# A change to a kernel

A Trainium2 kernel in raw Bass. Each change is traced through the code before it is run; then its result is given, and at the end why.

## The inputs

From the reference program:

~~~python
D_MODEL = 2048
BATCH = 1
SEQ = 256
DEPTH = 1
CHUNK = 64
EPS = 1e-6
POOL_WIDTH = 1024
POOL_WINDOWS = (2, 4, 8, 16)
N_POOL_GROUPS = 4
POOL_GROUP = POOL_WIDTH // N_POOL_GROUPS
N_Q_HEADS = 16
N_KV_HEADS = 4
HEAD_DIM = 64
ATTN_WIDTH = N_Q_HEADS * HEAD_DIM
KV_WIDTH = N_KV_HEADS * HEAD_DIM
WINDOW = 128
WINDOW_CHUNKS = WINDOW // CHUNK
CONV_WIDTH = 1024
CONV_KERNEL = 31
N_BRANCHES = 3
IN_SPLITS = (POOL_WIDTH, POOL_WIDTH, ATTN_WIDTH, KV_WIDTH, KV_WIDTH, ATTN_WIDTH,
             CONV_WIDTH, CONV_WIDTH, CONV_WIDTH, N_BRANCHES * D_MODEL)
IN_WIDTH = 2 * POOL_WIDTH + 2 * ATTN_WIDTH + 2 * KV_WIDTH + 3 * CONV_WIDTH + N_BRANCHES * D_MODEL
kernel_name = "hybrid_pool_swa_conformer_parallel"
_drawn_inputs = setup_inputs
def setup_inputs(seed: int = 0) -> dict:
    key = jax.random.key(seed)
    ks = jax.random.split(key, 20)
    f32 = jnp.float32
    def nrm(k, shape, scale):
        return jax.random.normal(k, shape, f32) * scale
    L, D = DEPTH, D_MODEL
    return {
        "x": nrm(ks[0], (BATCH, SEQ, D), 1.0),
        "c": nrm(ks[1], (BATCH, D), 1.0),
        "norm_g": 1.0 + nrm(ks[2], (L, D), 0.05),
        "w_ada": nrm(ks[3], (L, D, 3 * D), 0.5 * D ** -0.5),
        "b_ada": nrm(ks[4], (L, 3 * D), 0.01),
        "w_in": nrm(ks[5], (L, D, IN_WIDTH), D ** -0.5),
        "pool_w": nrm(ks[6], (L, N_POOL_GROUPS, POOL_GROUP, POOL_GROUP), POOL_GROUP ** -0.5),
        "pool_scale": 1.0 + nrm(ks[7], (L, POOL_WIDTH), 0.1),
        "attn_sink": nrm(ks[8], (L, N_Q_HEADS), 1.0),
        "conv_dw": nrm(ks[9], (L, CONV_KERNEL, CONV_WIDTH), CONV_KERNEL ** -0.5),
        "conv_dw_b": nrm(ks[10], (L, CONV_WIDTH), 0.01),
        "conv_ln_g": 1.0 + nrm(ks[11], (L, CONV_WIDTH), 0.05),
        "conv_ln_b": nrm(ks[12], (L, CONV_WIDTH), 0.01),
        "conv_pw": nrm(ks[13], (L, CONV_WIDTH, CONV_WIDTH), CONV_WIDTH ** -0.5),
        "w_branch_pool": nrm(ks[14], (L, POOL_WIDTH, D), POOL_WIDTH ** -0.5),
        "w_branch_attn": nrm(ks[15], (L, ATTN_WIDTH, D), ATTN_WIDTH ** -0.5),
        "w_branch_conv": nrm(ks[16], (L, CONV_WIDTH, D), CONV_WIDTH ** -0.5),
        "w_out": nrm(ks[17], (L, D, D), D ** -0.5),
        "final_g": 1.0 + nrm(ks[18], (D,), 0.05),
    }
def setup_inputs(seed=0):
    import zlib
    import numpy as np
    out = dict(_drawn_inputs(seed))
    spreads = {}
    factors = {'norm_g': 6.072,
     'b_ada': 8.0,
     'pool_scale': 5.814,
     'attn_sink': 8.0,
     'conv_dw_b': 64.0,
     'conv_ln_g': 49.522,
     'conv_ln_b': 200.0}
    for name, (base, spread) in spreads.items():
        noise = np.random.default_rng([zlib.crc32(name.encode()), seed]).standard_normal(out[name].shape)
        drawn = base * np.exp(spread * noise) if base else spread * noise
        out[name] = __import__('jax').numpy.asarray(drawn.astype(out[name].dtype))
    for name, factor in factors.items():
        out[name] = (out[name] * factor).astype(out[name].dtype)
    return out
~~~

## The kernel

This version passes the check below. Parts that the changes do not touch are left out, as marked.

~~~python
import concourse.bass as bass
from concourse import mybir
from contextlib import ExitStack
P = 128
D_MODEL, SEQ = 2048, 256
TH = SEQ // P
KT = D_MODEL // P
COLS = 512
PK = 4
RING = 4
EPS = 1e-6
BRANCH = 1024
BT = BRANCH // P
# ... lines 14 to 17 left out
WINDOWS = (2, 4, 8, 16)
PAD = 16
# ... lines 20 to 73 left out
def shifts(g):
    return sum(load[0] == "shift" for load in LOADS[:g + 1])
def raws(g):
    return g + 1 - shifts(g)
# ... lines 78 to 84 stand in the diff
    ALU = mybir.AluOpType
    ACT = mybir.ActivationFunctionType
    AX = mybir.AxisListType.X
    SHARE = 1280
    base = 16512
    KB = 1024
    def at(name, shape, dt, offset):
        return nc.alloc_sbuf_tensor_at(name, shape, dt, offset=base + offset)
    act_h = at("act_h", [P, KT, SEQ], F32R, 0)
# ... lines 94 to 96 left out
    raw = [at(f"raw{s}", [P, PK, COLS], F32, offset * KB) for s, offset in enumerate((96, 104, 112, 120, 128, 184))]
# ... lines 98 to 104 left out
    part = {name: at(f"part_{name}", [P, TH, COLS], F32, offset * KB)
            for name, offset in (("a1", 192), ("b1", 196), ("u0", 160), ("u1", 164), ("zp0", 140))}
    vec_rows = at("vec_rows", [P, P], F32, 192 * KB)
    tap_rows = at("tap_rows", [P, BRANCH], F32, 193 * KB)
    conv_slots = at("conv_slots", [P, BT + 2, SLOT], F32, 128 * KB)
    conv_low = at("conv_low", [P, BT + 2, SLOT], F32R, 128 * KB)
    conv_acc = conv_slots[:, 0:BT, 0:SEQ]
    ln_rstd = at("ln_rstd", [P, SEQ], F32, 140 * KB)
    ln_newton = at("ln_newton", [P, SEQ], F32, 141 * KB)
    squares = at("squares", [P, BT, SEQ], F32, 176 * KB)
    c_h = at("c_h", [P, BT, SEQ], F32R, 176 * KB)
    c_l = conv_low[:, 0:BT, 0:SEQ]
    glu_a = [at("glu_a0", [P, TH, COLS], F32, 184 * KB), part["a1"]]
    glu_b = at("glu_b", [P, TH, COLS], F32, 188 * KB)
# ... lines 119 to 127 stand in the diff
    probs_t = at("probs_t", [P, 2, COLS], F32, 156 * KB)
    zs_attn = at("zs_attn", [P, BT, SEQ], F32, 176 * KB)
    z_tok = at("z_tok", [P, TH, COLS], F32, 192 * KB)
# ... lines 131 to 137 stand in the diff
    y_l = at("y_l", [P, BT, SEQ], F32R, 152 * KB)
    merged = at("merged", [P, TH, D_MODEL], F32, 160 * KB)
    gate_sig = [at("gate_sig0", [P, TH, COLS], F32, 184 * KB), at("gate_sig1", [P, TH, COLS], F32, 188 * KB)]
    zs_conv = [at("zs_conv0", [P, TH, COLS], F32, 192 * KB), at("zs_conv1", [P, TH, COLS], F32, 196 * KB)]
# ... lines 142 to 148 left out
    taps = at("taps", [P, TAPS * BT], F32, 201 * KB + 384)
# ... lines 150 to 156 left out
    inv_count = at("inv_count", [P, 4, PAD], F32, 201 * KB + 4992)
# ... lines 158 to 176 left out
    with ctx:
# ... lines 178 to 182 left out
        pa = bank("side_a", [P, 2 * COLS])
        pb = bank("side_b", [P, 2 * COLS])
        pa_tok = pa[:, :].rearrange("p (h c) -> p h c", h=TH)
        pb_tok = pb[:, :].rearrange("p (h c) -> p h c", h=TH)
# ... lines 187 to 205 left out
        part_silu = sem("part_silu")
# ... lines 207 to 219 left out
        pool_mm, pool_z_used = sem("pool_mm"), sem("pool_z_used")
# ... lines 221 to 225 left out
        y_t, y_high, y_ready = sem("y_transposed"), sem("y_high"), sem("y_ready")
        merged_ready = sem("merged_ready")
        blocks_ready, blocks_stored = sem("blocks_ready"), sem("blocks_stored")
        turned = {name: sem(f"turned_{name}") for name in TURNS}
# ... lines 230 to 246 left out
        for j in range(2):
            SOURCE[f"u{j}"] = (w_in, COL_POOL_U + COLS * j)
            SOURCE[f"q{j}"] = (w_in, COL_Q + COLS * j)
            SOURCE[f"zp{j}"] = (w_in, COL_POOL_Z + COLS * j)
# ... lines 251 to 258 left out
        def freed(name):
            return acc_free[NUM[name] % 2], NUM[name] // 2 + 1
        def sums_of(name):
            return acc[NUM[name] % 2] if name in NUM else pa_tok
        PARTS = WIDTH - STAY
        part_banks = [pa[:, 0:COLS], pa[:, COLS:2 * COLS], pb[:, COLS:2 * COLS]]
        def part_turn(m, h):
            return 2 * (PARTS * (m // WIDTH) + m % WIDTH - STAY) + h
        def scale_columns(q):
            return pb[:, 1:1 + PK] if q else pb[:, COLS:COLS + PK]
# ... lines 269 to 272 left out
        def unit_pair(u):
            return u // 4
        def unit_heads(u):
# ... lines 276 to 281 stand in the diff
        def _(sp):
            sp.dma_start(c_in, a["c"][0].rearrange("(p k) -> p k", k=KT)).then_inc(c_loaded, 16)
            for g, (kind, q, i) in enumerate(LOADS):
# ... lines 285 to 319 left out
        def _(pool):
# ... lines 321 to 334 left out
            nc.gpsimd.iota(inv_count[:, 3, :], pattern=[[1, PAD]], base=1, channel_multiplier=0,
# ... lines 336 to 343 left out
            pool.dma_start(pool_w[:, :, :, :], a["pool_w"][0].rearrange("g (k p) n -> p g k n", p=P)
                           ).then_inc(pool_w_loaded, 16)
            nc.gpsimd.memset(conv_slots[:, 2:BT + 2, 0:TAPS - 1], 0.0)
            nc.gpsimd.memset(pool_in[:, :, 0:PAD], 0.0).then_inc(pads_ready, 1)
            def store_blocks(name):
                pool.wait_ge(blocks_ready, TURNS.index(name) + 1)
                for a_ in range(4):
                    pool.dma_start(scratch[name].rearrange("j b n a i -> j (b n) a i")[:, :, a_, :],
                                   blocks[name][QUAD * a_:QUAD * (a_ + 1), :, :, :, :].rearrange("j b t h i -> j (b t h) i")
                                   ).then_inc(blocks_stored, 16)
                pool.wait_ge(blocks_stored, 16 * 4 * (TURNS.index(name) + 1))
            def load_turned(name, dst):
                pool.dma_start(dst.rearrange("p t s -> p (t s)"), scratch[name].rearrange("j b n a i -> b j (n a i)")
                               ).then_inc(turned[name], 16)
            def load_rows(name, dst):
                for t in range(4):
                    pool.dma_start(dst[:, t, :], scratch[name].rearrange("j b (t h) a i -> t b j (h a i)", t=4)[t]
                                   ).then_inc(turned[name], 16)
            store_blocks("glu0")
            load_rows("glu0", conv_slots[:, 2:6, TAPS - 1:SLOT])
            store_blocks("u0")
# ... lines 365 to 374 stand in the diff
            load_turned("q0", q_chan[:, 0, :, :])
            store_blocks("q1")
            load_turned("q1", q_chan[:, 1, :, :])
            store_blocks("z1")
            load_turned("z1", zs_attn[:, 4:8, :])
# ... lines 380 to 386 stand in the diff
        def _(act):
            def split(m):
                if m < M_END:
# ... lines 390 to 399 left out
                    if m in HALVED:
                        nc.scalar.activation(wh[:, m % RING, low, :], raw[SLOT_OF[g]][:, low, :], ACT.Copy
                                             ).then_inc(half_high, 1)
                        act.wait_ge(loaded[SLOT_OF[g]], landed(g))
                        nc.scalar.activation(wh[:, m % RING, rest, :], raw[SLOT_OF[g]][:, rest, :], ACT.Copy
                                             ).then_inc(high_done, 1)
                        return
                    nc.scalar.activation(wh[:, m % RING], raw[SLOT_OF[g]][:, :, :], ACT.Copy).then_inc(high_done, 1)
            def evacuate(name, dst, func):
                act.wait_ge(used, END[name])
                nc.scalar.activation(dst, sums_of(name)[:, :, :], func).then_inc(acc_free[NUM[name] % 2], 1)
# ... lines 411 to 418 stand in the diff
                act.wait_ge(x_loaded[h], 16)
                if h:
                    act.wait_ge(x_squared, h)
# ... lines 422 to 425 left out
            for b in range(4):
                spread(x_chan[:, 4 * b:4 * b + 4, :], x_side(b), x_t, b + 1, x_copied)
            def copy_shift(q):
                spread(shift_rows[:, :], pb[:, 0:COLS], shift_done, 4 * (q + 1), shift_copied)
            def first_split_tile(t):
                act.wait_ge(first_loaded, 16)
                nc.scalar.activation(wh[:, 0, t, :], raw[SLOT_OF[load_of(0)]][:, t, :], ACT.Copy).then_inc(first_high, 1)
            def first_split_rest():
# ... lines 434 to 436 left out
                nc.scalar.activation(wh[:, 0, tiles, :], raw[SLOT_OF[g]][:, tiles, :], ACT.Copy).then_inc(high_done, 1)
            def modulate_tile(t):
                act.wait_ge(first_products, 1)
                act.wait_ge(mod_ready, 1)
                nc.scalar.activation(act_h[:, t, :], h_tmp[:, t, :], ACT.Identity, bias=mod_shift[:, t:t + 1]
                                     ).then_inc(h_high, 1)
            def modulate_second():
                act.wait_ge(mod_ready, 2)
                act.wait_ge(h_ready, PK)
                for t in range(PK):
                    last = nc.scalar.activation(act_h[:, PK + t, :], x_chan[:, PK + t, :], ACT.Identity,
                                                scale=mod_scale[:, t:t + 1], bias=mod_shift[:, t:t + 1])
                last.then_inc(h_high, PK)
            def modulate(q):
                act.wait_ge(mod_ready, q + 1)
                act.wait_ge(h_ready, PK * q)
                for t in range(PK):
                    last = nc.scalar.activation(h_tmp[:, t, :], x_chan[:, PK * q + t, :], ACT.Identity,
                                                scale=mod_scale[:, t:t + 1], bias=mod_shift[:, t:t + 1])
                last.then_inc(h_full, 1)
                act.wait_ge(h_full, q - 1)
                nc.scalar.activation(act_h[:, PK * q:PK * q + PK, :], h_tmp[:, :, :], ACT.Copy).then_inc(h_high, PK)
# ... lines 459 to 503 left out
            def copy_probs(u):
                width = COLS * (u % 2 + 1)
                act.wait_ge(probs_td, u + 1)
                nc.scalar.activation(probs_t[:, :, :].rearrange("p k c -> p (k c)")[:, 0:width],
                                     pb[:, 0:width], ACT.Copy).then_inc(probs_copied, 1)
            def take_heads(name, dst, func):
                act.wait_ge(used, END[name])
                for h in range(TH):
                    last = nc.scalar.activation(
                        dst[:, h, :].rearrange("p (g k d) -> p k g d", k=2, g=GROUP),
                        sums_of(name)[:, h, :].rearrange("p (k g d) -> p k g d", k=2, g=GROUP), func)
                last.then_inc(acc_free[NUM[name] % 2], 1)
            def attention_high(p):
                act.wait_ge(attn_ready, 4 * (p + 1))
                act.wait_ge(scores_done, UNITS)
                nc.scalar.activation(y_h[:, 4 * p:4 * p + 4, :], zs_attn[:, 4 * p:4 * p + 4, :], ACT.Copy
                                     ).then_inc(y_high, 1)
# ... lines 521 to 524 left out
            def square_result(j, h, ready):
# ... lines 526 to 528 left out
                res = out_tmp[:, h, :] if j == 3 else x_res[:, h, bass.ts(j, COLS)]
                nc.scalar.activation(square_dump, res, ACT.Square,
                                     accum_out=out_sums[:, 4 * h + j:4 * h + j + 1]).then_inc(res_squared, 1)
            for m in range(OPENING - WIDTH - RING + 1, M_END):
                if m == 22:
                    evacuate("b0", glu_b[:, :, :], ACT.Sigmoid)
                if m == 25:
                    act.wait_ge(part_done, 2)
                    nc.scalar.activation(part["b1"][:, :, :], part["b1"][:, :, :], ACT.Sigmoid).then_inc(part_silu, 1)
                if m == 28:
                    act.wait_ge(part_done, 5)
                    nc.scalar.activation(pool_silu[0][:, :, :], part["zp0"][:, :, :], ACT.Silu).then_inc(part_silu, 1)
                if m == 31:
# ... lines 542 to 551 stand in the diff
                    take_heads("za0", z_tok, ACT.Silu)
                if m == 63:
                    act.wait_ge(merged_ready, 4)
                    take_heads("q0", q_tok, ACT.Copy)
                if m == 67:
                    evacuate("kv", kv_tok[:, :, :], ACT.Copy)
                if m == 69:
                    spread(k_chan[:, :, :], pb[:, 0:COLS].rearrange("p (t s) -> p t s", t=2), k_t, 1, k_copied)
                if m == 71:
                    act.wait_ge(blocks_ready, TURNS.index("q0") + 1)
                    take_heads("q1", q_tok, ACT.Copy)
                if m == 75:
                    act.wait_ge(blocks_ready, TURNS.index("z0") + 1)
# ... lines 565 to 575 left out
                if m == 91:
                    act.wait_ge(pv_done, UNITS)
                    evacuate("zc1", zs_conv[1][:, :, :], ACT.Silu)
                if m in (35, 39, 47, 51):
# ... lines 580 to 585 stand in the diff
                    if j < 2:
                        act.wait_ge(turned[("q1", "z1")[j]], 16)
                    gate_sigmoid(f"ga{j}", j % 2, 3 + j)
                if m in (115, 119, 127, 131):
# ... lines 590 to 597 left out
                if m == 99:
                    act.wait_ge(ln_scaled, 1)
                    for t in range(BT):
                        last = nc.scalar.activation(conv_slots[:, t, 0:SEQ], conv_slots[:, t, 0:SEQ], ACT.Silu,
                                                    scale=vec[:, V_LN_G + t:V_LN_G + t + 1],
                                                    bias=vec[:, V_LN_B + t:V_LN_B + t + 1])
                    last.then_inc(ln_silu, 1)
                if m == 100:
                    act.wait_ge(ln_silu, 1)
# ... lines 607 to 613 stand in the diff
                    if q:
                        act.wait_ge(gate_rows_mm, q)
                    else:
                        nc.scalar.activation(ones_high[:, :], ones[:, :], ACT.Copy)
# ... lines 618 to 624 stand in the diff
                if m == 138:
                    nc.scalar.activation(out_rstd, x_var, ACT.Sqrt)
                split(m + RING)
            for h in range(TH):
# ... lines 629 to 633 left out
                nc.scalar.activation(some, some, ACT.Copy, scale=out_rstd[:, h:h + 1]).then_inc(out_high, 1)
# ... lines 635 to 637 left out
        def _(dve):
# ... lines 639 to 658 left out
            def gate_weights(m):
# ... lines 660 to 664 left out
                nc.vector.tensor_tensor(weights, weights, row, ALU.mult).then_inc(weights_gated, 1)
            def low_halves(number, dst_h, dst_l, src):
                dve.wait_ge(y_high, number)
                nc.vector.tensor_tensor(dst_l, src[:, :].rearrange("p (t s) -> p t s", t=4),
                                        dst_h.bitcast(F32), ALU.subtract).then_inc(y_ready, 1)
            def turn_blocks(name, src):
                for h in range(TH):
                    last = nc.vector.transpose(blocks[name][:, :, :, h, :].rearrange("p b t i -> p t b i"),
                                               src[:, h, :].rearrange("p (t b j) -> p t b j", t=4, b=4))
                last.then_inc(blocks_ready, 1)
# ... lines 675 to 680 left out
            def vectors():
                dve.wait_ge(vec_t, 1)
                nc.vector.tensor_copy(vec[:, :], pa[:, 0:V_ROWS])
                nc.vector.tensor_copy(taps[:, :], pa[:, P:P + TAPS * BT]).then_inc(vec_ready, 1)
# ... lines 685 to 687 left out
            def scale_piece(q, i):
# ... lines 689 to 694 left out
                for t in range(PK):
                    src, column = raw[SLOT_OF[g]][:, t, :], c_act[:, PK * i + t:PK * i + t + 1]
                    if i == 0 and t == 0:
                        last = nc.vector.tensor_scalar(ada_sums[:, :], src, column, None, ALU.mult)
                    else:
                        last = nc.vector.scalar_tensor_tensor(ada_sums[:, :], src, column, ada_sums[:, :],
# ... lines 701 to 703 left out
                last.then_inc(raw_done, 1)
# ... lines 705 to 728 left out
            def first_scaled():
                dve.wait_ge(x_copied, 1)
                for t in range(PK):
                    last = nc.vector.tensor_scalar(h_tmp[:, t, :], x_chan[:, t, :], mod_scale[:, t:t + 1], None, ALU.mult)
                last.then_inc(first_products, 1)
            def hidden_tile(t):
# ... lines 735 to 737 left out
                nc.vector.scalar_tensor_tensor(act_l[:, t, :], h_tmp[:, t, :], mod_shift[:, t:t + 1],
                                               act_h[:, t, :].bitcast(F32), ALU.add, ALU.subtract).then_inc(h_ready, 1)
            def hidden_full():
                dve.wait_ge(mod_ready, 2)
                dve.wait_ge(h_ready, PK)
                for t in range(PK):
                    last = nc.vector.tensor_scalar(h_tmp[:, t, :], x_chan[:, PK + t, :], mod_scale[:, t:t + 1],
                                                   mod_shift[:, t:t + 1], ALU.mult, ALU.add)
                chained(last)
            def hidden_low(q):
                dve.wait_ge(h_high, PK * (q + 1))
                nc.vector.tensor_tensor(act_l[:, PK * q:PK * q + PK, :], h_tmp[:, :, :],
                                        act_h[:, PK * q:PK * q + PK, :].bitcast(F32), ALU.subtract).then_inc(h_ready, PK)
# ... lines 751 to 757 left out
            def last_part(name):
# ... lines 759 to 762 left out
                if name in NUM:
                    ins.then_inc(acc_free[NUM[name] % 2], 1)
                    dve.wait_ge(*freed(name))
# ... lines 766 to 772 left out
            nc.vector.tensor_scalar(x_var, x_sum, 1.0 / D_MODEL, EPS, ALU.mult, ALU.add).then_inc(var_ready, 1)
            dve.wait_ge(var_ready, 1)
            inverse_root(x_rstd, x_var, newton, 1)
            for h in range(TH):
                last = nc.vector.tensor_scalar(x_tok[:, h, :], x_tok[:, h, :], x_rstd[:, h:h + 1], None, ALU.mult)
            last.then_inc(x_scaled, 1)
# ... lines 779 to 831 left out
            def conv_tap(i):
                pair, rest = i // (2 * TAPS), i % (2 * TAPS)
                k, t = rest // 2, 2 * pair + rest % 2
                if i == 0:
                    dve.wait_ge(pads_ready, 1)
                    dve.wait_ge(turned["glu0"], 64)
                if pair == 2 and rest == 0:
                    dve.wait_ge(turned["glu1"], 64)
                window, tap = conv_slots[:, t + 2, k:k + SEQ], taps[:, TAPS * t + k:TAPS * t + k + 1]
                sums = conv_slots[:, t, 0:SEQ]
                if k == 0:
                    if pair:
                        dve.wait_ge(conv_dve, i - 1)
                    ins = nc.vector.tensor_scalar(sums, window, tap, vec[:, V_DW_B + t:V_DW_B + t + 1],
                                                  ALU.mult, ALU.add)
                else:
                    dve.wait_ge(conv_dve, i - 1)
                    ins = nc.vector.scalar_tensor_tensor(sums, window, tap, sums, ALU.mult, ALU.add)
                ins.then_inc(conv_dve, 1)
            def pool_windows(i):
                dve.wait_ge(pads_ready, 1)
                dve.wait_ge(turned[f"u{i}"], 64)
                for g in (2 * i, 2 * i + 1):
                    u = pool_in[:, 2 * g:2 * g + 2, :]
                    src, reach = u, 1
                    for step in range(g + 1):
                        dst = (win_a, win_b)[step % 2]
                        lo = 2 * reach - 1
                        chained(nc.vector.tensor_tensor(dst[:, :, lo:PAD + SEQ], src[:, :, lo:PAD + SEQ],
                                                        src[:, :, lo - reach:PAD + SEQ - reach], ALU.add))
                        src, reach = dst, 2 * reach
                    early = src[:, :, PAD:2 * PAD]
                    chained(nc.vector.tensor_tensor(early, early,
                                                    inv_count[:, g:g + 1, :].broadcast_to([P, 2, PAD]), ALU.mult))
                    tokens = u[:, :, PAD:2 * PAD]
                    nc.vector.tensor_tensor(tokens, early, tokens, ALU.subtract)
                    tokens = u[:, :, 2 * PAD:PAD + SEQ]
                    last = nc.vector.scalar_tensor_tensor(tokens, src[:, :, 2 * PAD:PAD + SEQ], 1.0 / WINDOWS[g],
                                                          tokens, ALU.mult, ALU.subtract)
                    if g == 2 * i:
# ... lines 872 to 885 stand in the diff
                masked = probs[:, 0:GROUP * width].rearrange("p (g k) -> p g k", g=GROUP)
                shown = mask[:, 0:P] if u % 2 == 0 else mask[:, P:P + SEQ]
                first = 2 * GROUP * unit_pair(u)
# ... lines 889 to 897 left out
                nc.vector.scalar_tensor_tensor(masked, scores, HEAD_DIM ** -0.5,
                                               shown.unsqueeze(1).broadcast_to([P, GROUP, width]),
                                               ALU.mult, ALU.add).then_inc(scores_read, 1)
# ... lines 901 to 904 left out
                nc.vector.tensor_scalar(neg_max, row_max, -1.0, None, ALU.mult).then_inc(max_ready, 1)
            def normalize(u):
# ... lines 907 to 911 left out
                nc.vector.tensor_tensor(heads, heads, inv_den.unsqueeze(2).broadcast_to([P, GROUP, width]), ALU.mult
                                        ).then_inc(probs_ready, 1)
            def attend(u):
                h, tile = u % 2, 4 * unit_pair(u) + PAIRS * (u // 2 % 2)
                dve.wait_ge(pv_done, u + 1)
                dve.wait_ge(turned[f"z{unit_pair(u)}"], 16)
# ... lines 918 to 920 left out
            def attention_low(p):
                tiles = slice(4 * p, 4 * p + 4)
                dve.wait_ge(y_high, 3 + p)
                dve.wait_ge(probs_td, UNITS)
                nc.vector.tensor_tensor(y_l[:, tiles, :], zs_attn[:, tiles, :], y_h[:, tiles, :].bitcast(F32), ALU.subtract
                                        ).then_inc(y_ready, 1)
            def merge(branch, j):
# ... lines 928 to 930 left out
                dve.wait_ge(*freed("g" + branch + str(j)))
                dve.wait_ge(used, END[name])
                if branch == "p":
                    nc.vector.tensor_tensor(total, sums_of(name)[:, :, :], gates, ALU.mult
                                            ).then_inc(acc_free[NUM[name] % 2], 1)
                    dve.wait_ge(*freed(name))
                    nc.vector.engine_nop().then_inc(merged_ready, 1)
                else:
                    nc.vector.tensor_tensor(gates, sums_of(name)[:, :, :], gates, ALU.mult
                                            ).then_inc(acc_free[NUM[name] % 2], 1)
                    dve.wait_ge(*freed(name))
                    nc.vector.tensor_tensor(total, total, gates, ALU.add).then_inc(merged_ready, 1)
            def gate_piece(q, i):
# ... lines 944 to 947 left out
                for t in range(PK):
                    column, src = c_act[:, PK * i + t:PK * i + t + 1], raw[SLOT_OF[g]][:, t, :]
                    if i == 0 and t == 0:
                        last = nc.vector.tensor_scalar(gate_sums[:, :], src, column, None, ALU.mult)
                    else:
# ... lines 953 to 956 left out
                        last = nc.vector.scalar_tensor_tensor(gate_sums[:, :], src, column, gate_sums[:, :],
                                                              ALU.mult, ALU.add)
                    last.then_inc(gate_summed if t < PK - 1 else raw_done, 1)
            def residual(j):
                name, cols = f"o{j}", bass.ts(j, COLS)
# ... lines 962 to 964 left out
                nc.vector.tensor_tensor(out_tmp[:, :, :], sums_of(name)[:, :, :],
                                        gate_rows[:, cols].unsqueeze(1).broadcast_to([P, TH, COLS]), ALU.mult
                                        ).then_inc(acc_free[NUM[name] % 2], 1)
                dve.wait_ge(*freed(name))
                nc.vector.tensor_tensor(x_res[:, :, cols], x_res[:, :, cols], out_tmp[:, :, :], ALU.add
                                        ).then_inc(res_ready, 1)
            def scale_result(j):
                cols = bass.ts(j, COLS)
# ... lines 973 to 975 left out
                nc.vector.tensor_tensor(x_res[:, :, cols], x_res[:, :, cols],
                                        final_rows[:, cols].unsqueeze(1).broadcast_to([P, TH, COLS]), ALU.mult)
            taps_done = 0
            for m in range(OPENING - WIDTH - RING + 1, M_END):
                if m == 20:
                    add_part(m)
                if m == 22:
                    dve.wait_ge(*freed("b0"))
                    nc.vector.tensor_tensor(glu_a[0][:, :, :], sums_of("a0")[:, :, :], glu_b[:, :, :], ALU.mult
                                            ).then_inc(acc_free[NUM["a0"] % 2], 1)
                    dve.wait_ge(*freed("a0"))
                    turn_blocks("glu0", glu_a[0][:, :, :])
                if m in (23, 24, 25, 26, 27):
                    last_part(OPEN[m - 21])
# ... lines 990 to 1001 stand in the diff
                    pool_gated((m - 34) // 2)
                if m in (37, 39):
                    b = (m - 37) // 2
# ... lines 1005 to 1011 stand in the diff
                if m == 61:
                    dve.wait_ge(*freed("za0"))
                    dve.wait_ge(merged_ready, 4)
                    turn_blocks("z0", z_tok[:, :, :])
                if m == 65:
                    dve.wait_ge(*freed("q0"))
                    dve.wait_ge(turned["z0"], 16)
                    turn_blocks("q0", q_tok[:, :, :])
                if m == 73:
                    dve.wait_ge(*freed("q1"))
                    dve.wait_ge(turned["q0"], 16)
                    turn_blocks("q1", q_tok[:, :, :])
                if m == 77:
                    dve.wait_ge(*freed("za1"))
                    turn_blocks("z1", z_tok[:, :, :])
# ... lines 1027 to 1035 left out
                if m == 92:
                    dve.wait_ge(conv_dve, BT * TAPS)
                    nc.vector.tensor_reduce(ln_stat[:, :], conv_acc.rearrange("p t s -> p s t"), AX, ALU.add
                                            ).then_inc(ln_partial, 1)
                if m == 94:
                    dve.wait_ge(ln_summed, 1)
                    chained(nc.vector.tensor_scalar(ln_stat[:, :], pa[:, 0:SEQ], 1.0 / BRANCH, None, ALU.mult))
# ... lines 1043 to 1048 left out
                if m == 98:
                    dve.wait_ge(ln_sq_summed, 1)
                    nc.vector.tensor_scalar(ln_stat[:, :], pa[:, COLS:COLS + SEQ], 1.0 / BRANCH, EPS,
                                            ALU.mult, ALU.add).then_inc(var_ready, 1)
                    dve.wait_ge(var_ready, 2)
                    inverse_root(ln_rstd[:, :], ln_stat[:, :], ln_newton[:, :], 2)
                    nc.vector.tensor_tensor(conv_acc, conv_acc, ln_rstd[:, :].unsqueeze(1).broadcast_to([P, BT, SEQ]),
                                            ALU.mult).then_inc(ln_scaled, 1)
# ... lines 1057 to 1060 left out
                if m in (110, 112):
                    j = (m - 110) // 2
                    name = f"pw{j}"
                    dve.wait_ge(*freed(f"zc{j}"))
# ... lines 1065 to 1075 left out
                if m in (116, 122, 128, 134):
# ... lines 1077 to 1080 left out
                    nc.vector.tensor_tensor(row, row, pa[:, 0:COLS], ALU.add).then_inc(gate_added, 1)
# ... lines 1082 to 1106 left out
            for h in range(TH):
# ... lines 1108 to 1115 left out
                nc.vector.tensor_scalar(total, total, 1.0 / D_MODEL, EPS, ALU.mult, ALU.add).then_inc(var_ready, 1)
# ... lines 1117 to 1119 left out
                for lo in (0, SHARE // 2):
                    some = x_res[:, h, lo:lo + SHARE // 2]
                    nc.vector.tensor_scalar(some, some, out_rstd[:, h:h + 1], None, ALU.mult).then_inc(out_ready, 1)
        @block.tensor
        def _(pe):
# ... lines 1125 to 1163 left out
            def transpose4(dst, src, ready):
                for t in range(4):
                    for h in range(TH):
                        ins = nc.tensor.transpose(dst[:, SEQ * t + P * h:SEQ * t + P * (h + 1)],
                                                  src(h, t), ident[:, :])
                ins.then_inc(ready, 1)
            def block_of(buf, col=0):
                return lambda h, t: buf[:, h, col + P * t:col + P * (t + 1)]
# ... lines 1172 to 1208 left out
            def x_transposes(b):
                if b >= 2:
                    pe.wait_ge(x_copied, b - 1)
                dst = x_side(b)
# ... lines 1213 to 1233 left out
            def busy(columns):
                nc.tensor.matmul(pa[:, COLS:COLS + columns], ident[:, :], x_tok[:, 0, 0:columns], start=True, stop=True)
# ... lines 1236 to 1246 left out
            for k in range(QUARTERS - 1):
                if k:
                    pe.wait_ge(h_ready, PK * (k + 1))
                for j in range(WIDTH):
# ... lines 1251 to 1253 left out
                    elif j < STAY:
                        piece(act_h, act_l, PK * k, m, sums_of(OPEN[j]), k == 0, False)
# ... lines 1256 to 1260 left out
                        modulation(k + 1)
            pe.wait_ge(h_ready, KT)
            def pool_mix(i):
                pe.wait_ge(mixed_ready, i + 1)
# ... lines 1265 to 1277 stand in the diff
                h = u % 2
                width = P * (h + 1)
                if u:
                    pe.wait_ge(scores_read, u)
                else:
                    pe.wait_ge(y_ready, 2)
                pe.wait_ge(turned[f"q{unit_pair(u)}"], 16)
                pe.wait_ge(k_copied, 1)
                for n, j, hkv, g in sorted(unit_heads(u), key=lambda head: (head[3], head[1])):
                    rows = slice(HEAD_DIM * j, HEAD_DIM * (j + 1))
                    ins = nc.tensor.matmul(pa[:, SEQ * n:SEQ * n + width], q_chan[rows, unit_pair(u), g, P * h:P * (h + 1)],
                                           k_chan[rows, unit_pair(u), 0:width], start=True, stop=True)
                ins.then_inc(scores_done, 1)
            def unit_transpose(u):
# ... lines 1292 to 1296 left out
                for kt in range(h + 1):
                    for g in range(GROUP):
                        ins = nc.tensor.transpose(pb[:, COLS * kt + P * g:COLS * kt + P * (g + 1)],
                                                  probs[:, g * width + P * kt:g * width + P * (kt + 1)], ident[:, :])
                ins.then_inc(probs_td, 1)
            def unit_values(u):
                h = u % 2
                pe.wait_ge(probs_copied, u + 1)
                for kt in range(h + 1):
                    for j in range(2):
                        first = SEQ + HEAD_DIM * (2 * unit_pair(u) + j)
                        ins = nc.tensor.matmul(pb[HEAD_DIM * j:HEAD_DIM * (j + 1), 0:PAIRS * P],
# ... lines 1309 to 1312 left out
            def column_sums(dst, ready):
                nc.tensor.matmul(dst, ones[:, :], ln_stat[:, :], start=True, stop=True).then_inc(ready, 1)
            for m in range(OPENING - WIDTH, M_END - RING):
# ... lines 1316 to 1323 left out
                lhs = (act_h, act_l)
                if name in ("bp0", "ba0", "bc0"):
                    lhs = (y_h, y_l)
                    pe.wait_ge(y_ready, {"bp0": 1, "ba0": 3, "bc0": 5}[name] + i)
                elif name[0] == "b" and name[1] in "pac":
                    lhs = (y_h, y_l)
                elif name[:2] == "pw":
                    lhs = (c_h, c_l)
                    pe.wait_ge(ln_ready, 1)
                elif name == "o0":
                    pe.wait_ge(y_ready, 7 + i)
# ... lines 1335 to 1346 stand in the diff
                    for t in range(2):
                        for h in range(TH):
                            ins = nc.tensor.transpose(pb[:, SEQ * t + P * h:SEQ * t + P * (h + 1)],
# ... lines 1350 to 1359 left out
                if m == 93:
                    pe.wait_ge(ln_partial, 1)
                    pe.wait_ge(scores_read, UNITS)
                    column_sums(pa[:, 0:SEQ], ln_summed)
                if m == 97:
                    pe.wait_ge(ln_partial, 2)
                    column_sums(pa[:, COLS:COLS + SEQ], ln_sq_summed)
                if m in (111, 113):
                    b = (m - 111) // 2
                    pe.wait_ge(*freed(f"pw{b}"))
                    if b:
                        pe.wait_ge(y_ready, 4)
                    else:
                        pe.wait_ge(var_ready, 2)
                    transpose4((pa, pb)[b], block_of(zs_conv[b]), y_t)
                if m in (114, 120, 126, 132):
# ... lines 1376 to 1379 left out
                    else:
                        pe.wait_ge(y_ready, 5)
# ... lines 1382 to 1384 left out
                if m in (131, 133, 135, 137):
# ... lines 1386 to 1389 left out
                    else:
                        pe.wait_ge(y_ready, (6, 7, 0, 8)[j])
                    transpose4((pb, pb, pa, pb)[j], block_of(merged, COLS * j), y_t)
            pe.wait_ge(*freed("o1"))
# ... lines 1394 to 1420 left out
~~~

## The check

Each version is built for the chip and then run in the instruction-level simulator with its race detector on. The run must end, and the outputs must be finite and agree with the reference within bounds. A version can fail by a data race, a semaphore race, a deadlock, NaN or inf, wrong values, a read of memory that it has not written, or a refusal by the build. The simulator fills memory that was never written with NaN and refuses most reads of bytes that still belong to an earlier tile.

## Change 1, to the kernel above

~~~diff
--- before.py
+++ after.py
@@ -78,7 +78,7 @@
 HALVED = (1, WIDTH - 2, WIDTH - 1, WIDTH)
 TAPS_AT = {m: 4 for m in range(27, 89)}
 QUAD = 32
-TURNS = ("glu0", "u0", "u1", "glu1", "z0", "q0", "q1", "z1")
+TURNS = ("glu0", "u0", "u1", "zp0", "zp1", "glu1", "z0", "q0", "q1", "z1")
 def program(nc, a, out):
     F32 = mybir.dt.float32
     F32R = mybir.dt.float32r
@@ -119,9 +119,9 @@
     pool_in = at("pool_in", [P, BT, PAD + SEQ], F32, 144 * KB)
     win_a = at("win_a", [P, 2, PAD + SEQ], F32, 144 * KB + 8704)
     win_b = at("win_b", [P, 2, PAD + SEQ], F32, 144 * KB + 10880)
-    pool_silu = [part["zp0"], at("pool_silu1", [P, TH, COLS], F32, 188 * KB)]
+    pool_silu = [part["zp0"], at("pool_silu1", [P, TH, COLS], F32, 164 * KB)]
     pool_w = at("pool_w", [P, 4, 2, SEQ], F32, 168 * KB)
-    zs_pool = at("zs_pool", [P, TH, BRANCH], F32, 176 * KB)
+    zs_pool = at("zs_pool", [P, BT, SEQ], F32, 176 * KB)
     k_chan = at("k_chan", [P, KV_HEADS // 2, SEQ], F32, 140 * KB)
     q_chan = at("q_chan", [P, 2, GROUP, SEQ], F32, 144 * KB)
     probs = at("probs", [P, GROUP * SEQ], F32, 152 * KB)
@@ -131,7 +131,8 @@
     q_tok = at("q_tok", [P, TH, COLS], F32, 188 * KB)
     kv_tok = at("kv_tok", [P, TH, COLS], F32, 196 * KB)
     blocks = {name: at(f"blocks_{name}", [P, 4, 4, TH, QUAD], F32, offset * KB)
-              for name, offset in (("glu0", 176), ("u0", 180), ("u1", 184), ("glu1", 196), ("z0", 184), ("q0", 184), ("q1", 184), ("z1", 188))}
+              for name, offset in (("glu0", 176), ("u0", 180), ("u1", 184), ("glu1", 196),
+                                   ("zp0", 188), ("zp1", 160), ("z0", 184), ("q0", 184), ("q1", 184), ("z1", 188))}
     scratch = {name: nc.dram_tensor(f"turned_{name}", (QUAD, 4, 4 * TH, 4, QUAD), F32, kind="Internal").ap()
                for name in TURNS}
     y_h = at("y_h", [P, BT, SEQ], F32R, 144 * KB)
@@ -276,6 +277,8 @@
             for n in range(GROUP):
                 j = n // PAIRS
                 yield n, j, 2 * unit_pair(u) + j, PAIRS * (u // 2 % 2) + n % PAIRS
+        def by_tiles(bank_):
+            return bank_[:, :].rearrange("p (t s) -> p t s", t=4)
         def score_step(u):
             return 71 + 2 * u
         @block.sync
@@ -365,10 +368,13 @@
             load_rows("u0", pool_in[:, 0:4, PAD:PAD + SEQ])
             store_blocks("u1")
             load_rows("u1", pool_in[:, 4:8, PAD:PAD + SEQ])
+            for i in range(2):
+                store_blocks(f"zp{i}")
+                load_turned(f"zp{i}", zs_pool[:, 4 * i:4 * i + 4, :])
             store_blocks("glu1")
             load_rows("glu1", conv_slots[:, 6:10, TAPS - 1:SLOT])
             store_blocks("z0")
-            pool.wait_ge(y_t, 2)
+            pool.wait_ge(y_ready, 2)
             load_turned("z0", zs_attn[:, 0:4, :])
             store_blocks("q0")
             pool.wait_ge(used, END["bp3"])
@@ -380,7 +386,7 @@
             pool.wait_ge(used, END["pw1"])
             pool.dma_start(x_res[:, :, :], x_rows).then_inc(x_res_loaded, 16)
             pool.dma_start(final_rows[:, :], a["final_g"].partition_broadcast(P)).then_inc(final_loaded, 16)
-            pool.wait_ge(y_t, 4)
+            pool.wait_ge(y_t, 2)
             pool.dma_start(gate_rows[:, :], a["b_ada"][0, 2 * D_MODEL:3 * D_MODEL].partition_broadcast(P)
                            ).then_inc(gate_b_loaded, 16)
         @block.scalar
@@ -411,8 +417,6 @@
             def spread(dst, src, ready, count, signal):
                 act.wait_ge(ready, count)
                 nc.scalar.activation(dst, src, ACT.Copy).then_inc(signal, 1)
-            def by_tiles(bank_):
-                return bank_[:, :].rearrange("p (t s) -> p t s", t=4)
             act.wait_ge(c_loaded, 16)
             nc.scalar.activation(c_act, c_in, ACT.Silu).then_inc(c_ready, 1)
             for h in range(TH):
@@ -542,10 +546,10 @@
                     evacuate("zp1", pool_silu[1][:, :, :], ACT.Silu)
                 if m in (36, 38):
                     b = (m - 36) // 2
-                    act.wait_ge(y_t, 1 + b)
+                    act.wait_ge(pool_z_used, 1 + b)
                     for t in range(4):
                         k = 4 * b + t
-                        last = nc.scalar.activation(y_h[:, k, :], (pb, pa)[b][:, bass.ts(t, SEQ)], ACT.Copy,
+                        last = nc.scalar.activation(y_h[:, k, :], zs_pool[:, k, :], ACT.Copy,
                                                     scale=vec[:, V_POOL_SCALE + k:V_POOL_SCALE + k + 1])
                     last.then_inc(y_high, 1)
                 if m == 59:
@@ -580,6 +584,8 @@
                     j = (35, 39, 47, 51).index(m)
                     if j == 0:
                         act.wait_ge(turned["u1"], 64)
+                    if j == 1:
+                        act.wait_ge(turned["zp0"], 16)
                     gate_sigmoid(f"gp{j}", j % 2, max(j - 1, 0))
                 if m in (79, 83, 99, 103):
                     j = (79, 83, 99, 103).index(m)
@@ -607,7 +613,7 @@
                     nc.scalar.activation(c_h[:, :, :], conv_acc, ACT.Copy).then_inc(ln_high, 1)
                 if m in (111, 113):
                     b = (m - 111) // 2
-                    spread(y_h[:, 4 * b:4 * b + 4, :], by_tiles((pa, pb)[b]), y_t, 3 + b, y_high)
+                    spread(y_h[:, 4 * b:4 * b + 4, :], by_tiles((pa, pb)[b]), y_t, 1 + b, y_high)
                 if m in (113, 119, 125, 131):
                     q = (m - 113) // 6
                     act.wait_ge(raw_done, raws(LOAD_OF["gate", q, 3]))
@@ -618,7 +624,7 @@
                     nc.scalar.activation(gate_high[:, :], gate_sums[:, :], ACT.Copy).then_inc(sums_high, 1)
                 if m in (131, 133, 135, 137):
                     j = (m - 131) // 2
-                    spread(act_h[:, 4 * j:4 * j + 4, :], by_tiles((pb, pb, pa, pb)[j]), y_t, 5 + j, y_high)
+                    spread(act_h[:, 4 * j:4 * j + 4, :], by_tiles((pb, pb, pa, pb)[j]), y_t, 3 + j, y_high)
                 if m in (140, 144, 148):
                     for h in range(TH):
                         square_result((m - 140) // 4, h, (m - 140) // 4 + 1)
@@ -872,14 +878,10 @@
                         chained(last)
                 last.then_inc(mixed_ready, 1)
             def pool_gated(i):
-                half = zs_pool[:, :, bass.ts(i, COLS)]
+                half = zs_pool[:, 4 * i:4 * i + 4, :]
                 dve.wait_ge(pool_mm, i + 1)
-                if i:
-                    dve.wait_ge(*freed("zp1"))
-                else:
-                    dve.wait_ge(part_silu, 2)
-                nc.vector.tensor_tensor(half, (pb_tok, pa_tok)[i], pool_silu[i][:, :, :], ALU.mult
-                                        ).then_inc(pool_z_used, 1)
+                dve.wait_ge(turned[f"zp{i}"], 16)
+                nc.vector.tensor_tensor(half, by_tiles((pb, pa)[i]), half, ALU.mult).then_inc(pool_z_used, 1)
             def score_max(u):
                 width = P * (u % 2 + 1)
                 scores = pa[:, :].rearrange("p (g k) -> p g k", g=GROUP)[:, :, 0:width]
@@ -990,12 +992,18 @@
                 if m in (25, 26):
                     dve.wait_ge(part_done, m - 22)
                     turn_blocks(f"u{m - 25}", part[f"u{m - 25}"][:, :, :])
-                if m == 26:
+                if m == 33:
                     dve.wait_ge(part_silu, 1)
                     nc.vector.tensor_tensor(glu_a[1][:, :, :], glu_a[1][:, :, :], part["b1"][:, :, :], ALU.mult
                                             ).then_inc(glu_ready, 1)
                     dve.wait_ge(glu_ready, 1)
                     turn_blocks("glu1", glu_a[1][:, :, :])
+                if m == 29:
+                    dve.wait_ge(part_silu, 2)
+                    turn_blocks("zp0", pool_silu[0][:, :, :])
+                if m == 32:
+                    dve.wait_ge(*freed("zp1"))
+                    turn_blocks("zp1", pool_silu[1][:, :, :])
                 if m in (31, 33):
                     pool_windows((m - 31) // 2)
                 if m in (34, 36):
@@ -1005,7 +1013,7 @@
                     dve.wait_ge(y_high, 1 + b)
                     for t in range(4):
                         k = 4 * b + t
-                        last = nc.vector.scalar_tensor_tensor(y_l[:, k, :], (pb, pa)[b][:, bass.ts(t, SEQ)],
+                        last = nc.vector.scalar_tensor_tensor(y_l[:, k, :], zs_pool[:, k, :],
                                                               vec[:, V_POOL_SCALE + k:V_POOL_SCALE + k + 1],
                                                               y_h[:, k, :].bitcast(F32), ALU.mult, ALU.subtract)
                     last.then_inc(y_ready, 1)
@@ -1265,13 +1273,12 @@
                 pe.wait_ge(pool_w_loaded, 16)
                 pe.wait_ge(turned[f"u{i}"], 64)
                 dst = (pb, pa)[i]
-                for h in range(TH):
-                    for gg in range(2):
-                        g = 2 * i + gg
+                for gg in range(2):
+                    g = 2 * i + gg
+                    for t in range(2):
                         for k in range(2):
-                            lo = PAD + P * h
-                            ins = nc.tensor.matmul(dst[:, COLS * h + SEQ * gg:COLS * h + SEQ * (gg + 1)],
-                                                   pool_in[:, 2 * g + k, lo:lo + P], pool_w[:, g, k, :],
+                            ins = nc.tensor.matmul(dst[:, bass.ts(2 * gg + t, SEQ)], pool_w[:, g, k, bass.ts(t, P)],
+                                                   pool_in[:, 2 * g + k, PAD:PAD + SEQ],
                                                    start=(k == 0), stop=(k == 1))
                 ins.then_inc(pool_mm, 1)
             def unit_scores(u):
@@ -1335,12 +1342,6 @@
                 piece(*lhs, PK * i, m, sums_of(name), first, i == pieces - 1)
                 if m in (33, 35):
                     pool_mix((m - 33) // 2)
-                if m == 36:
-                    pe.wait_ge(pool_z_used, 1)
-                    transpose4(pb, block_of(zs_pool, 0), y_t)
-                if m == 38:
-                    pe.wait_ge(pool_z_used, 2)
-                    transpose4(pa, block_of(zs_pool, COLS), y_t)
                 if m == 69:
                     pe.wait_ge(*freed("kv"))
                     pe.wait_ge(y_ready, 1)
~~~

### Trace

1. The hunks in order.
- `TURNS` gains `zp0`, `zp1` between `u1` and `glu1`, adding two `turned` semaphores and two DRAM scratches.
- `pool_silu[1]` moves from 188 KB to 164 KB. `zs_pool` becomes `[P, BT, SEQ]`, still 8 KB at 176.
- `blocks` gains `zp0` at 188 and `zp1` at 160, 4 KB each.
- `by_tiles` moves to the outer scope.
- The Pool queue stores and loads both zp halves. The z0 load waits `y_ready, 2`, and the gate row load waits `y_t, 2`.
- ACT at m 36/38 reads `zs_pool` after `pool_z_used`. Its gp1 step waits `turned["zp0"]`. The `y_t` counts drop by two.
- `pool_gated` multiplies in channel layout. The glu1 product and turn move from m 26 to 33; zp turns appear at 29 and 32. `y_l` reads `zs_pool`.
- `pool_mix` swaps its operands. Two PE transposes vanish.

2. Do the turns meet their numbers? DVE increments `blocks_ready` at m = 22, 25, 26, 29, 32, 33 for glu0, u0, u1, zp0, zp1, glu1. These are 1 to 6, exactly `TURNS.index(name) + 1`. The glu1 block stands textually before the zp ones, but m decides the order. Later z0, q0, q1, z1 become 7 to 10, and the printed ACT waits use `TURNS.index`. `blocks_stored` is a full 64 per turn, awaited before the next one.

3. Layout of a turned half. `turn_blocks` gives `blocks[32a+j, b, t, h, i] = src[32a+i, h, 128t+32b+j]`. `load_turned` puts (b j) on partitions and (t h a i) along the row. So partition 32b+j, tile t, token 128h+32a+i holds channel 128t+32b+j. `zs_pool[:, 4*i + t, s]` is natural channel order, the order that `k = 4*b + t` and `V_POOL_SCALE + k` take.

4. `pool_mix` by hand. For i=0, gg=0, t=0: lhsT `pool_w[:, 0, k, 0:128]` is [128 in, 128 out], and rhs `pool_in[:, k, 16:272]` is [128 in, 256 tokens]. The output is `pb[:, 0:256]`, output channels 0 to 127. For i=0, gg=1, t=1 it is slot 3, columns 768:1024. For i=1, gg=1, t=1: g=3, pa slot 3, channel tile 7 = 4+3. Contraction channel 128k+p is the same on both sides. Each output is 1 KB inside one bank. Two groups share a bank, but the k loop is innermost, so each is finished before the next `start`; the PSUM page says that clears bits and not data. The sums are right.

5. `pool_gated(i)` has one PSUM and one SBUF operand, both [P,4,256], within VectorE's rules. `pool_mm, i + 1` and `turned[f"zp{i}"], 16` cover both inputs. Each zp load is one DMA, so 16 is its full count.

6. Does the lost PE transpose leave `pool_in` exposed? `y_h` (144 to 152 KB) lies over `pool_in`, eight tiles of 1088 bytes. The old ACT wait on `y_t, 1` also implied that `pool_mix(1)` was finished; `pool_z_used, 1` does not. `y_h[:, 0:4]` covers bytes 0 to 4096. Tiles 4 to 7, which `pool_mix(1)` reads, start at 4352. Tiles 0 to 3 are done through `pool_mm` 1. For b=1 the bytes 4096 to 8192 need `pool_mm` 2, and `pool_z_used, 2` brings it.

7. And `y_l`? It starts at 152 KB, byte 8192 from 144, while tile 7 runs to 8704. So `y_l[:, 0, :]` at m 37 overwrites 512 bytes that `pool_mix(1)` reads, with `y_high, 1` alone as its direct wait. DVE has however already passed `pool_gated(1)` at m=36, whose `dve.wait_ge(pool_mm, i + 1)` demands 2. The windows in `win_a`, `win_b` are DVE's own, earlier, and that same `pool_mm` 2 covers them too, since `pool_mix(1)` first waits `mixed_ready` 2, which the last window step raises.

8. `pool_silu[1]` at 164 KB lies over `part["u1"]`. DVE reads that at m=26 in `turn_blocks`. ACT writes at m=31, but at m=28 it waited `part_done, 5`. The fifth increment comes from `last_part` at DVE m=27, behind the m=26 transposes on a strict FIFO queue. That is ordered.

9. `blocks_zp1` at 160 KB lies over `part["u0"]`, last read by DVE at m=25; the write is DVE's at m=32. `blocks_zp0` at 188 lies over `glu_b`, last read by DVE at m=22. `gate_sig[1]` at 188 is written at ACT m=39, after the new `turned["zp0"]` wait, which follows the store. `merged` over 160 to 168 KB starts with DVE merges after END of bp0, which needs `y_ready` 2, hence DVE m=36 and `turned["zp1"]`. The zp1 store has drained by then.

10. DMA loads into 176 to 184 KB lie over `blocks_glu0` and `blocks_u0`, whose stores the Pool queue has waited out. Later the z0 load covers tiles 0 to 3 of `zs_pool`. ACT reads them before `y_high`, DVE waits `y_high` and then raises `y_ready`; at 2 all readers are finished. The z1 load is later in the queue.

11. Delayed glu1. `part["a1"]`, `part["b1"]` at 192 to 200 KB stay alive until m=33. Behind the glu1 turn's own write of `blocks_glu1` at 196 KB at DVE m=33, the next printed writers are z_tok at ACT m=59 and kv_tok at m=67. Before z_tok, ACT's own m=36 wait on `pool_z_used` places it after DVE m=33. For kv_tok the store must be drained: four taps per m from 27 place i=124 at m=58, with `turned["glu1"], 64`. DVE's part in the weight splits is left out, so the link to kv is not printed in full; the Pool queue also stores glu1 before z0. `take_heads("q1")` waits later still. The pool chain is awaited by DVE at 58, far ahead of 67. Tap pairs 0 and 1 touch slots 0 to 5 only, so the later load into 6 to 9 disturbs nothing.

12. Could it lock? DVE 29 waits ACT 28, which waits DVE 27. DVE 32 waits ACT 31 and zp1's matmuls. DVE 33 needs ACT 25. PE 33 needs DVE 31 (`mixed_ready` 1); DVE 34 needs PE 33 and the zp0 load; PE 35 needs DVE 33; DVE 36 needs PE 35 and the zp1 load; ACT 36 and 38 need DVE 34 and 36; DVE 37 and 39 need ACT. The Pool queue's z0 load needs `y_ready` 2 from DVE 39, and z0's turn is at 61. Every edge goes back.

13. Counts of `y_t`: printed PE increments are now two at 111/113 and four at 131 to 137, and waits are 1, 2, then 3 to 6. The gate load wants 2, formerly 4. `y_high` and `y_ready` keep their numbers. PE's next use of pb at 69 waits `y_ready, 1`, and of pa at 71 `y_ready, 2`, both after the DVE reads of PSUM.

14. Weighing. No fault was found. The riskiest access is `y_l[:, 0, :]` over the tail of `pool_in` tile 7, closed by `dve.wait_ge(pool_mm, i + 1)` in `pool_gated(1)`; next is `pool_silu[1]` over `part["u1"]`, closed by `act.wait_ge(part_done, 5)`. What remains open is the unprinted link for kv_tok and hidden buffers. The forecast is that the version passes.

Verdict before the run: it passes the check (chance of passing: 87 in 100).

### Result

The version passed the check. It also gave the right result on a Trainium2 chip.

## Why change 1 passed

A near version deadlocked:

~~~text
DeadlockException: Deadlock detected!
simulate(): machine quiescent with 27 timeline(s) still parked — deadlock:
  core 0 I-1333: parked on SemWait { wait: SyncWait { sync_type: semaphore, id: 182, ant_name: Some("y_transposed"), wait_mode: sem_ge_imm, wait_value: Some(5), wait_reg: None }, receive_overhead_ns: 8 }
  core 0 I-3018: parked on SemWait { wait: SyncWait { sync_type: semaphore, id: 183, ant_name: Some("y_high"), wait_mode: sem_ge_imm, wait_value: Some(7), wait_reg: None }, receive_overhead_ns: 7 }
[cut]
~~~

From that version to this one:

~~~diff
--- before.py
+++ after.py
@@ -79,5 +79,5 @@
 TAPS_AT = {m: 4 for m in range(27, 89)}
 QUAD = 32
-TURNS = ("glu0", "u0", "u1", "glu1", "zp0", "zp1", "z0", "q0", "q1", "z1")
+TURNS = ("glu0", "u0", "u1", "zp0", "zp1", "glu1", "z0", "q0", "q1", "z1")
 def program(nc, a, out):
     F32 = mybir.dt.float32
@@ -369,9 +369,9 @@
             store_blocks("u1")
             load_rows("u1", pool_in[:, 4:8, PAD:PAD + SEQ])
-            store_blocks("glu1")
-            load_rows("glu1", conv_slots[:, 6:10, TAPS - 1:SLOT])
             for i in range(2):
                 store_blocks(f"zp{i}")
                 load_turned(f"zp{i}", zs_pool[:, 4 * i:4 * i + 4, :])
+            store_blocks("glu1")
+            load_rows("glu1", conv_slots[:, 6:10, TAPS - 1:SLOT])
             store_blocks("z0")
             pool.wait_ge(y_ready, 2)
@@ -625,5 +625,5 @@
                 if m in (131, 133, 135, 137):
                     j = (m - 131) // 2
-                    spread(act_h[:, 4 * j:4 * j + 4, :], by_tiles((pb, pb, pa, pb)[j]), y_t, 5 + j, y_high)
+                    spread(act_h[:, 4 * j:4 * j + 4, :], by_tiles((pb, pb, pa, pb)[j]), y_t, 3 + j, y_high)
                 if m in (140, 144, 148):
                     for h in range(TH):
@@ -993,5 +993,5 @@
                     dve.wait_ge(part_done, m - 22)
                     turn_blocks(f"u{m - 25}", part[f"u{m - 25}"][:, :, :])
-                if m == 26:
+                if m == 33:
                     dve.wait_ge(part_silu, 1)
                     nc.vector.tensor_tensor(glu_a[1][:, :, :], glu_a[1][:, :, :], part["b1"][:, :, :], ALU.mult
~~~

The easiest place to break is the count on `y_t`. The change removes the two PE transposes at m 36 and 38, so PE raises `y_t` only at 111 and 113, then at 131, 133, 135 and 137: six increments in all. Every later threshold must drop by two. This version does that: `y_t, 1 + b`, the Pool queue's `pool.wait_ge(y_t, 2)`, and `y_t, 3 + j` in the spread to `act_h`.

The near version kept `y_t, 5 + j`. At m = 131 PE has raised the semaphore to 3, but ACT wants 5. The message prints exactly `y_transposed` at 5. The other printed wait, `y_high` at 7, fits: two increments come from the pool branch, two from attention, two from m 111/113, and the seventh is the one that this blocked spread would have given. That waiter is likely a call of `low_halves`, whose `dve.wait_ge(y_high, number)` is printed while its call sites are left out. PE's later increments cannot rescue ACT: at m = 133 PE waits `y_ready` at 7, and the seventh increment of `y_ready` has to come from a low-half step behind that `y_high` wait. So `y_t` stays at 3, although six increments are written. The near version's other differences reorder the glu1 and zp turns, each in step with its own `TURNS`, and do not touch this count.

The removed transposes also ordered the overwriting of `pool_in`. For `y_l` tile 0 that order now comes from `dve.wait_ge(pool_mm, i + 1)` in `pool_gated(1)`, ahead of the write on the DVE queue. The rule of matching increments and thresholds comes from the code and the message.

The trace in hindsight. The forecast was right. Step 13 decided it: two increments, then four, against waits 1, 2, then 3 to 6. That is the count the near version missed. Steps 6 and 7 rightly close the `pool_in` overlap.

Step 9 is false in "`merged` over 160 to 168 KB": `[P, TH, D_MODEL]` in F32 is 16 KB, so it spans 160 to 176 KB. The ordering argument there is unaffected.

Step 11 leaned on the left-out tap loop and on DVE's left-out part in the weight splits; the passing run showed no race at `kv_tok`, and the chip run gave right values, which does not show the ordering itself. Steps 9 and 12 also used left-out merge and `last_part` lines.

To carry over. When a change removes instructions that increment a shared counting semaphore, recount the remaining increments and lower every later threshold on every queue. Also find what now orders the buffer overwrites that the removed waits ordered.
